# A change to a kernel

A Trainium2 kernel in Tile. Each change is traced through the code before it is run; then its result is given, and at the end why.

## The inputs

From the reference program:

~~~python
D_MODEL = 1024
BATCH = 1
SEQ = 512
DEPTH = 1
CHUNK = 64
PLE_DIM = 256
EPS = 1e-6
D_SGU = 1024
SGU_BLOCK = 128
SGU_HEADS = 8
SGU_HEAD_DIM = D_SGU // SGU_HEADS
D_CONV = 1024
CONV_WIDTH = 31
D_POOL = 1024
POOL_WINDOWS = (2, 4, 8, 16)
POOL_GROUPS = len(POOL_WINDOWS)
POOL_GROUP_DIM = D_POOL // POOL_GROUPS
N_BRANCH = 3
D_IN = 2 * D_SGU + 2 * D_CONV + D_POOL + N_BRANCH * D_MODEL
SPLITS = (2 * D_SGU, 2 * D_SGU + 2 * D_CONV, 2 * D_SGU + 2 * D_CONV + D_POOL)
D_FF = -(-8 * D_MODEL // (3 * 256)) * 256
GDN_HEADS = 4
GDN_DK = 128
GDN_DV = 128
GDN_CONV = 4
ATT_HEADS = 8
ATT_DH = 64
ATT_BAND = 9
REL_CLIP = 128
D_FF_2 = 2816
FFN_CONV = 3
KEY_A = GDN_HEADS * GDN_DK
VAL_A = GDN_HEADS * GDN_DV
WIDTH_B = ATT_HEADS * ATT_DH
IN_SIZES = (KEY_A, KEY_A, VAL_A, VAL_A, GDN_HEADS, GDN_HEADS,
            WIDTH_B, WIDTH_B, WIDTH_B, D_MODEL, D_MODEL)
IN_SPLITS = tuple(sum(IN_SIZES[:i + 1]) for i in range(len(IN_SIZES) - 1))
D_IN_2 = sum(IN_SIZES)
def setup_inputs(seed=0):
    out = dict(first_inputs(seed))
    for name, value in second_inputs(seed + 1).items():
        if name != "x":
            out[name + "_2"] = value
    return out
def setup_inputs(seed=0):
    import zlib
    import numpy as np
    out = dict(_drawn_inputs(seed))
    spreads = {}
    factors = {'g_sgu_v': 3.12,
     'b_sgu_v': 8.0,
     'b_dw': 3.539,
     'b_conv_ln': 7.383,
     'norm_mix_w_2': 8.0,
     'gdn_norm_w_2': 8.0,
     'rel_bias_2': 3.293,
     'norm_ffn_w_2': 17.074,
     'conv_ffn_b_2': 18.206,
     'norm_final_w_2': 7.466}
    for name, (base, spread) in spreads.items():
        noise = np.random.default_rng([zlib.crc32(name.encode()), seed]).standard_normal(out[name].shape)
        drawn = base * np.exp(spread * noise) if base else spread * noise
        out[name] = __import__('jax').numpy.asarray(drawn.astype(out[name].dtype))
    for name, factor in factors.items():
        out[name] = (out[name] * factor).astype(out[name].dtype)
    return out
~~~

## The kernel

This version passes the check below. Parts that the changes do not touch are left out, as marked.

~~~python
from collections import deque
from contextlib import ExitStack
from itertools import cycle
import concourse.bass as bass
import concourse.tile as tile
from concourse import mybir
F32 = mybir.dt.float32
F32R = mybir.dt.float32r
I32 = mybir.dt.int32
AF = mybir.ActivationFunctionType
ALU = mybir.AluOpType
AX = mybir.AxisListType
P = 128
T = 512
D = 1024
NB = 8
NT = 4
DFF = 2816
NF = DFF // P
EPS = 1e-6
TAPS = 31
NEG = -1e30
DH_SCALE = 64 ** -0.5
DK_SCALE = 128 ** -0.5
VEC = {}
# ... lines 26 to 35 left out
NVEC = _col
def build(tc, d, out):
    nc = tc.nc
    root = ExitStack()
    act = nc.scalar
    dve = nc.vector
    pe = nc.tensor
    const = root.enter_context(tc.tile_pool(name="const", bufs=1))
    wp = root.enter_context(tc.tile_pool(name="wp", bufs=1))
    acts = root.enter_context(tc.tile_pool(name="acts", bufs=1))
    small = root.enter_context(tc.tile_pool(name="small", bufs=1))
    dram = root.enter_context(tc.tile_pool(name="dram", bufs=1, space=bass.MemoryType.DRAM))
    S = {}
    ALL = slice(0, T)
    HALVES = (slice(0, T // 2), slice(T // 2, T))
    vec = const.tile([P, NVEC], F32, name="vec")
    gin = const.tile([P, NB], F32, name="gin")
    ident = const.tile([P, P], F32, name="ident")
    ones = const.tile([P, P], F32, name="ones")
    def v(name, i=0):
        o, _ = VEC[name]
        return vec[:, o + i:o + i + 1]
    def blk(pool, tag, bufs, dt=F32, shape=(P, T)):
        return pool.tile(list(shape), dt, tag=tag, bufs=bufs, name=tag)
    def tmp():
        return blk(small, "t", 4)
    def sgt():
        return blk(small, "sg", 3)
    PS = {}
    def open_psum(name, banks):
        if PS:
            PS["stack"].close()
        PS["stack"] = ExitStack()
        PS["pool"] = PS["stack"].enter_context(
            tc.tile_pool(name=name, bufs=1, space=bass.MemoryType.PSUM, reuse_waits="tile"))
        PS["banks"] = banks
        PS["aux"] = "aux"
    def auxps(tag=None):
        tag = tag or PS["aux"]
        return PS["pool"].tile([P, T], F32, tag=tag, bufs=PS["banks"][tag], name=tag)
    def mmps():
        return auxps("mm")
    def acopy(o, i, scale=1.0):
        act.activation(out=o, in_=i, func=AF.Copy, scale=scale)
    def tt(o, a, b, op):
        dve.tensor_tensor(out=o, in0=a, in1=b, op=op)
    def ts(o, a, s1, s2, op0, op1=None):
        if op1 is None:
            dve.tensor_scalar(out=o, in0=a, scalar1=s1, scalar2=None, op0=op0)
        else:
            dve.tensor_scalar(out=o, in0=a, scalar1=s1, scalar2=s2, op0=op0, op1=op1)
    def stt(o, a, s, b, op0, op1):
        dve.scalar_tensor_tensor(out=o, in0=a, scalar=s, in1=b, op0=op0, op1=op1)
    def split(src, hi, lo):
        acopy(hi, src)
        tt(lo, src, hi.bitcast(F32), ALU.subtract)
    def split_scaled(src, g, hi, lo):
        acopy(hi, src, g)
        stt(lo, src, g, hi.bitcast(F32), ALU.mult, ALU.subtract)
    def pair(set_):
        if set_ == "A":
            return blk(acts, "xh", 8, F32R), blk(acts, "xl", 8, F32R)
        return blk(acts, "th", 8, F32R), blk(acts, "tl", 8, F32R)
    class Parts:
        def __init__(self, tiles):
            self.tiles = tiles
        def __getitem__(self, key):
            c = key[1]
            i = c.start // T
            return self.tiles[i][:, c.start - i * T:c.stop - i * T]
    def prep(src, hold=None):
        n = src.shape[-1]
        raw = wp.tile([P, D], F32, tag="raw", bufs=2, name="raw")
# ... lines 109 to 118 left out
        hi = wp.tile([P, D], F32R, tag="whi", bufs=4, name="whi")
        lo = wp.tile([P, D], F32R, tag="wlo", bufs=4, name="wlo")
        split(raw[:, :n], hi[:, :n], lo[:, :n])
        return hi, lo
    def mm3(ps, wh, wl, xh, xl, first, last):
        pe.matmul(ps, wh, xh, start=first, stop=False)
        pe.matmul(ps, wh, xl, start=False, stop=False)
        pe.matmul(ps, wl, xh, start=False, stop=last)
    def bcast_mid(ap2, n):
        return ap2.unsqueeze(1).to_broadcast([ap2.shape[0], n, ap2.shape[1]])
    def bcast_last(ap2, n):
        return ap2.unsqueeze(2).to_broadcast([ap2.shape[0], ap2.shape[1], n])
    def v3(ap2):
        return ap2.rearrange("p (b t) -> p b t", t=P)
    def rsqrt_small(m, shape, out=None, tag=""):
        it = small.tile(shape, I32, tag="rs_i" + tag, bufs=2, name="rs_i")
        y = small.tile(shape, F32, tag="rs_y" + tag, bufs=2, name="rs_y")
        t = small.tile(shape, F32, tag="rs_t" + tag, bufs=2, name="rs_t")
# ... lines 137 to 149 left out
    def rstd_tm(sqs, scale, c=ALL, out=None, tag=""):
        b0, b1 = c.start // P, c.stop // P
        ps = auxps()
        for b in range(b0, b1):
            for i, s in enumerate(sqs):
                pe.matmul(ps[:, b - b0:b - b0 + 1], s[:, b * P:(b + 1) * P], ones[:, 0:1],
                          start=(i == 0), stop=(i == len(sqs) - 1))
        m = small.tile([P, b1 - b0], F32, tag="rs_m" + tag, bufs=2, name="rs_m")
        ts(m, ps[:, :b1 - b0], scale, EPS, ALU.mult, ALU.add)
        return rsqrt_small(m, [P, b1 - b0], out, tag)
    def rowcast(y):
        nb = y.shape[1]
        dg = blk(*S["dg"])
        tt(v3(dg)[:, :nb], bcast_mid(ident, nb), bcast_last(y, P), ALU.mult)
        r = auxps()
        pe.matmul(r[:, :nb * P], ones, dg[:, :nb * P], start=True, stop=True)
        return r[:, :nb * P]
    class SqSum:
        def __init__(self):
            self.acc = None
            self.last = []
        def add(self, src, c=ALL, last=False):
            sq = blk(small, "sq", 3)
            act.activation(out=sq[:, c], in_=src, func=AF.Square)
            if last:
                self.last = [sq]
            elif self.acc is None:
                assert c == ALL
                self.acc = sq
            else:
                tt(self.acc[:, c], self.acc[:, c], sq[:, c], ALU.add)
        def parts(self):
            return [self.acc] + self.last
    steps = []
    bgq = deque()
    def step(fn, chunk=None, bg=2400, hold=None):
        steps.append((chunk, fn, bg, hold))
    def emit():
# ... lines 188 to 191 left out
        LA = 2
# ... lines 193 to 210 left out
    def flush_bg():
        while bgq:
            bgq.popleft()[1]()
    def kchunks(kb):
        kmax = 8 if kb <= 8 else -(-kb // (-(-kb // 8)))
        return [(k0, min(kb, k0 + kmax)) for k0 in range(0, kb, kmax)]
    def linear(name, nbs, kb, xs, consume, bg=2400, tag="mm"):
        for n in nbs:
            st = {}
            for k0, k1 in kchunks(kb):
                def fn(wh, wl, n=n, k0=k0, k1=k1, st=st):
                    if k0 == 0:
                        st["ps"] = auxps(tag)
                    for k in range(k0, k1):
                        xh, xl = xs(k)
                        w = slice((k - k0) * P, (k - k0 + 1) * P)
                        mm3(st["ps"], wh[:, w], wl[:, w], xh, xl, k == 0, k == kb - 1)
                    if k1 == kb:
                        consume(n, st["ps"], ALL)
                step(fn, d[name][n][:, k0 * P:k1 * P], bg)
    def linear_halves(name, nbs, kb, xs, consume, then=None, hold=None):
        held = {}
        for hf, c in enumerate(HALVES):
            order = [(n, k) for n in nbs for k in kchunks(kb)]
            if hf:
                order.sort(key=lambda nk: nk[1])
            for n, (k0, k1) in order:
                def body(n=n, k0=k0, k1=k1, c=c):
                    if k0 == 0:
                        held[n, "ps"] = mmps()
                    ps = held[n, "ps"][:, :T // 2]
                    wh, wl = held[n, k0]
                    for k in range(k0, k1):
                        xh, xl = xs(k)
                        w = slice((k - k0) * P, (k - k0 + 1) * P)
                        mm3(ps, wh[:, w], wl[:, w], xh[:, c], xl[:, c], k == 0, k == kb - 1)
                    if k1 == kb:
                        consume(n, ps, c)
                if hf == 0:
                    def fn(wh, wl, n=n, k0=k0, body=body):
                        held[n, k0] = (wh, wl)
                        body()
                    step(fn, d[name][n][:, k0 * P:k1 * P], hold=hold and hold(n, k0))
                else:
                    step(body)
            if then is not None:
                step(lambda c=c: then(c))
    def linear_tm(name, halves, kb, xs, consume, tag2, between=None):
        for hf in halves:
# ... lines 260 to 262 left out
            for k0, k1 in zip(cuts, cuts[1:]):
                def fn(wh, wl, hf=hf, k0=k0, k1=k1, st=st):
# ... lines 265 to 275 left out
                    if k1 == kb:
                        for tb in range(NT):
                            consume(hf, tb, st["ps"][tb])
                step(fn, d[name][hf][:, k0 * T:k1 * T])
                if between is not None and (hf, k1) == (0, 6):
                    step(between)
    def xa(k):
        return S["A"][k]
    def xb(k):
        return S["B"][k]
    def to_dram(name, src):
        t = dram.tile([P, T], F32, tag=name, name=name)
        nc.sync.dma_start(t, src)
        return t
# ... lines 290 to 292 left out
    def begin():
        open_psum("ps1", {"mm": 5, "aux": 3})
        p1 = S["p1"] = st1.enter_context(tc.tile_pool(name="p1", bufs=1, reuse_waits="tile"))
        nc.sync.dma_start(gin, d["gin"])
        dve.memset(ones, 1.0)
        act.activation(out=small.tile([P, 1], F32, name="warm"), in_=ones[:, :1], func=AF.Gelu_apprx_tanh)
        warm = auxps()
# ... lines 300 to 307 left out
    def x_first(k):
        for i in range(len(S["B"]), min(k + 2, NB)):
            hi, lo = pair("B")
            split_scaled(S["h"][i], gin[:, i:i + 1], hi, lo)
            S["B"].append((hi, lo))
            for n in ((1, 2) if i == 0 else (i + 2,) if i + 2 < NB else ()):
                nc.scalar.dma_start(S["h"][n], d["xT"][n])
        return S["B"][k]
    step(begin)
    def begin2():
        p1 = S["p1"]
        nc.scalar.dma_start(ident, d["ident"])
        for k in range(NB):
            x_first(k)
        ss = SqSum()
        for n in range(NB):
            ss.add(S["h"][n])
        S["Rtm"] = small.tile([P, NT], F32, tag="Rtm", bufs=2, name="Rtm")
        dve.tensor_copy(S["Rtm"], rstd_tm(ss.parts(), 1.0 / D))
        r = blk(small, "R", 1)
        acopy(r, rowcast(S["Rtm"]))
        for n in range(NB):
            t = tmp()
# ... lines 331 to 335 left out
        S["wsT"] = p1.tile([P, 8, P], F32, name="wsT")
        S["bs"] = p1.tile([P, 8, P], F32, name="bs")
# ... lines 338 to 346 left out
    def sgu_v(hf, tb, ps):
        t = blk(S["p1"], "vm", 8)
        act.activation(out=t, in_=ps, func=AF.Gelu_apprx_tanh, scale=S["Rtm"][:, tb:tb + 1])
        S["v"][tb][hf] = t
    linear_tm("w_sv", range(2), 8, x_first, sgu_v, "aux", begin2)
    def sgu_ln():
        mv = small.tile([P, NT, 2], F32, tag="mv", bufs=1, name="mv")
        for tb in range(NT):
            st = small.tile([P, 2, dve.BN_STATS_DIM], F32, tag="bst", bufs=2, name="bst")
            for hf in range(2):
                dve.bn_stats(out=st[:, hf, :], in_=S["v"][tb][hf])
            dve.bn_aggr(out=mv[:, tb, :], in_=st)
        m = small.tile([P, NT], F32, tag="rs_m", bufs=2, name="rs_m")
        ts(m, mv[:, :, 1], EPS, None, ALU.add)
# ... lines 361 to 367 left out
        S["B"] = [None] * NB
    step(sgu_ln)
    def conv_gate(n, ps, c):
        S["csig"] = sgt()
        act.activation(out=S["csig"], in_=ps, func=AF.Sigmoid)
    def conv_a(n, ps, c):
# ... lines 374 to 376 left out
        def first():
            act.activation(out=acc, in_=h, func=AF.Identity, scale=v("w_dw", n * TAPS + TAPS - 1),
                           bias=v("b_dw", n))
        bgq.append((0, first))
        for s in range(1, TAPS):
            def tap(s=s):
                stt(acc[:, s:], h[:, :T - s], v("w_dw", n * TAPS + TAPS - 1 - s), acc[:, s:],
                    ALU.mult, ALU.add)
            bgq.append((640, tap))
        if n == 1:
            def sum0():
                S["cs"] = blk(S["p1"], "cs", 1)
                tt(S["cs"], S["cv"][0], S["cv"][1], ALU.add)
            bgq.append((600, sum0))
        elif n > 1:
            bgq.append((600, lambda: tt(S["cs"], S["cs"], acc, ALU.add)))
    def conv_ln():
        flush_bg()
        mu = auxps()
        pe.matmul(mu, ones, S["cs"], start=True, stop=True)
        ss = SqSum()
        for n in range(NB):
            stt(S["cv"][n], mu, -1.0 / D, S["cv"][n], ALU.mult, ALU.add)
            ss.add(S["cv"][n])
        r = rowcast(rstd_tm(ss.parts(), 1.0 / D))
        for n in range(NB):
            tt(S["cv"][n], S["cv"][n], r, ALU.mult)
# ... lines 404 to 419 left out
    def gate(n, ps, c):
        S["sig"] = sgt()
        act.activation(out=S["sig"], in_=ps, func=AF.Sigmoid)
    S["mg"] = [None] * NB
    def br_a(n, ps, c):
        S["mg"][n] = blk(S["p1"], "vm", 8)
        tt(S["mg"][n], ps, S["sig"], ALU.mult)
    S["pl"] = {}
    def pool_z(n, ps, c):
        gi = n // 2
        w = 2 << gi
        z = blk(S["p1"], "z", 2)
        acopy(z, ps)
        s = z
        for k in range(gi + 1):
            sh = 1 << k
            ns = blk(S["p1"], "s", 2)
            tt(ns[:, sh:], s[:, sh:], s[:, :T - sh], ALU.add)
            acopy(ns[:, :sh], s[:, :sh])
            s = ns
        o, _ = VEC["rec"]
        pl = tmp()
        stt(pl[:, w - 1:], s[:, w - 1:], 1.0 / w, z[:, w - 1:], ALU.mult, ALU.subtract)
        tt(pl[:, :w - 1], s[:, :w - 1], vec[:, o:o + w - 1], ALU.mult)
        tt(pl[:, :w - 1], pl[:, :w - 1], z[:, :w - 1], ALU.subtract)
        hi = blk(S["p1"], "ph", 4, F32R)
        lo = blk(S["p1"], "plo", 4, F32R)
        split(pl, hi, lo)
        S["pl"][n] = (hi, lo)
    def pool_mm(n, ps, c):
        hi, lo = pair("B")
        split_scaled(ps, v("s_pool", n), hi, lo)
        S["B"][n] = (hi, lo)
    def br_c(n, ps, c):
        t = tmp()
        tt(t, ps, S["sig"], ALU.mult)
        tt(S["mg"][n], S["mg"][n], t, ALU.add)
    def pmm(gi):
        return [("w_pool", 2 * gi + i, 2, lambda k, gi=gi: S["pl"][2 * gi + k], pool_mm) for i in range(2)]
    seq = [("w_su", n, 8, xa, sgu_u) for n in range(NB)]
    z = [("w_z", n, 8, xa, pool_z) for n in range(NB)]
    for n in range(NB):
        if n == NB - 1:
            seq += z[0:4]
        seq += [("w_g0", n, 8, xa, gate), ("w_sgu_out", n, 8, xb, br_a)]
    seq += pmm(0) + z[4:6] + pmm(1) + z[6:8] + pmm(2) + [("w_g2", 0, 8, xa, gate)] + pmm(3)
    for n in range(NB):
        if n:
            seq += [("w_g2", n, 8, xa, gate)]
        seq += [("w_pool_out", n, 8, xb, br_c)]
    conv_at = (0, 5, 9, 13, 17, 36, 40, 44)
    for i, (name, n, kb, xs, consume) in enumerate(seq):
        if i in conv_at:
            linear("w_cg", [conv_at.index(i)], 8, xa, conv_gate)
            linear("w_ca", [conv_at.index(i)], 8, xa, conv_a)
        linear(name, [n], kb, xs, consume)
    step(conv_ln)
    S["sg1"] = [None] * NB
    def gate1(n, ps, c):
        S["sg1"][n] = blk(S["p1"], *(("hc", 2), ("z", 2), ("s", 2), ("ph", 4))[n // 2])
        act.activation(out=S["sg1"][n], in_=ps, func=AF.Sigmoid)
    def conv_split():
        for n in range(NB):
            hi, lo = pair("B")
            split(S["cv"][n], hi, lo)
            S["B"][n] = (hi, lo)
    step(conv_split)
    linear("w_g1", range(NB), 8, xa, gate1)
    def br_b(n, ps, c):
        if n == 0:
            S["A"] = [None] * NB
        t = tmp()
        tt(t, ps, S["sg1"][n], ALU.mult)
        tt(t, t, S["mg"][n], ALU.add)
        hi, lo = pair("A")
        split(t, hi, lo)
        S["A"][n] = (hi, lo)
    linear("w_conv_out", range(NB), 8, xb, br_b)
    def load_h():
        st1.close()
        S["hp"] = hp.enter_context(tc.tile_pool(name="hp", bufs=1, reuse_waits="tile"))
        S["pf"] = st2.enter_context(tc.tile_pool(name="pf", bufs=1, reuse_waits="tile"))
        S["dg"] = (S["pf"], "dg", 1)
        for n in range(NB):
            S["h"][n] = blk(S["hp"], "h", 8)
            nc.scalar.dma_start(S["h"][n], d["xT"][n])
        S["p"] = []
        for k in range(2):
            t = tmp()
            nc.scalar.dma_start(t, d["pT"][k])
            hi, lo = blk(S["pf"], "fh", 14, F32R), blk(S["pf"], "fh", 14, F32R)
            split(t, hi, lo)
            S["p"].append((hi, lo))
    step(load_h)
    def post(gname, new):
        def fn(n, ps, c):
            if n == 0:
                S["y"] = {}
                S["ss"] = SqSum()
            if n not in S["y"]:
                S["y"][n] = new()
            acopy(S["y"][n][:, c], ps, v(gname, n))
            S["ss"].add(ps, c)
        return fn
    w_out_post = post("g_mix_post", lambda: blk(S["pf"], "fh", 14))
    S["R"] = None
    def to_ffn(c):
        r = rowcast(rstd_tm(S["ss"].parts(), 1.0 / D, c))
        if c.start == 0:
            S["B"] = [pair("B") for _ in range(NB)]
            S["R"] = blk(small, "R", 1)
            S["ss2"] = SqSum()
            S["ss2"].acc = blk(small, "sq", 3)
        for n in range(NB):
            y, h = S["y"][n][:, c], S["h"][n][:, c]
            tt(y, y, r, ALU.mult)
            tt(h, h, y, ALU.add)
            hi, lo = S["B"][n]
            split_scaled(h, v("g_ffn_pre", n), hi[:, c], lo[:, c])
        for n in range(NB):
            h = S["h"][n][:, c]
            if n == 0:
                act.activation(out=S["ss2"].acc[:, c], in_=h, func=AF.Square)
            else:
                S["ss2"].add(h, c)
        acopy(S["R"][:, c], rowcast(rstd_tm(S["ss2"].parts(), 1.0 / D, c)))
        if c.start:
            S["f"] = [None] * NF
            S["sigs"] = {}
    linear("w_out", range(5), 8, xa, w_out_post)
    linear_halves("w_out", range(5, NB), 8, xa, w_out_post, to_ffn,
                  hold=lambda n, k0: lambda: blk(S["pf"], "fl", 14, F32R))
    S["pd"] = [None] * NB
    def ple_p(n, ps, c):
        t = tmp()
        acopy(t, ps)
        S["pd"][n] = to_dram(f"pd{n}", t)
    linear("w_ple", range(NB), 2, lambda k: S["p"][k], ple_p)
    def f_pair(j, set_):
        if j >= 8:
            return blk(S["pf"], "fh", 14, F32R), blk(S["pf"], "fl", 14, F32R)
        return pair(set_)
    def f_in(n, ps, c):
        R = S["R"][:, c]
        j = n % NF
        if n < NF:
            if j not in S["sigs"]:
                S["sigs"][j] = sgt()
            t = S["sigs"][j][:, c]
            tt(t, ps, R, ALU.mult)
            act.activation(out=t, in_=t, func=AF.Silu)
            tt(t, t, R, ALU.mult)
        else:
            t = tmp()[:, c]
            tt(t, ps, S["sigs"][j][:, c], ALU.mult)
            if S["f"][j] is None:
                S["f"][j] = f_pair(j, "A")
            hi, lo = S["f"][j]
            split(t, hi[:, c], lo[:, c])
    order = [n for j in range(NF) for n in (j, NF + j)]
    linear_halves("w_ffn_in", order[:3], 8, xb, f_in)
    linear("w_ffn_in", order[3:], 8, xb, f_in)
    ffn_post = post("g_ffn_post", lambda: blk(acts, "th", 8))
    S["xd"] = [None] * NB
    def to_ple(c):
        r = rowcast(rstd_tm(S["ss"].parts(), 1.0 / D, c))
        if c.start == 0:
            S["A"] = [pair("A") for _ in range(NB)]
        for n in range(NB):
            y, h = S["y"][n][:, c], S["h"][n][:, c]
            tt(y, y, r, ALU.mult)
            tt(h, h, y, ALU.add)
            hi, lo = S["A"][n]
            split(h, hi[:, c], lo[:, c])
    def hold_ffn(n, k0):
        return (lambda: blk(acts, "tl", 8, F32R)) if n == NB - 1 and k0 < 16 else None
    linear("w_ffn_out", range(NB - 2), NF, lambda k: S["f"][k], ffn_post)
    linear_halves("w_ffn_out", [NB - 2, NB - 1], NF, lambda k: S["f"][k], ffn_post, to_ple, hold_ffn)
    def ple_gate(n, ps, c):
        if n == 0 and c.start == 0:
            S["B"] = [None] * NB
            S["pw"] = {}
            S["ss"] = SqSum()
            S["ss"].acc = blk(small, "sq", 3)
        if n not in S["pw"]:
            S["pw"][n] = blk(S["pf"], "fh", 14)
            nc.sync.dma_start(S["pw"][n], S["pd"][n])
            S["B"][n] = pair("B")
        pw = S["pw"][n][:, c]
        sg = sgt()[:, c]
        act.activation(out=sg, in_=ps, func=AF.Sigmoid)
        h = S["h"][n][:, c]
        tt(sg, sg, pw, ALU.mult)
        tt(h, h, sg, ALU.add)
        hi, lo = S["B"][n]
        split_scaled(h, v("norm_mix_w_2", n), hi[:, c], lo[:, c])
        if n == 0:
            act.activation(out=S["ss"].acc[:, c], in_=h, func=AF.Square)
        else:
            S["ss"].add(h, c)
        if c.stop == T:
            S["xd"][n] = to_dram(f"xd{n}", S["h"][n])
    linear_halves("w_ple_gate", range(3), 8, xa, ple_gate)
    linear("w_ple_gate", range(3, NB), 8, xa, ple_gate)
    st3 = ExitStack()
    def to_second():
        st2.close()
        hp.close()
        open_psum("ps2", {"mm": 2, "g0": 2, "g1": 2, "att": 2})
        PS["aux"] = "g0"
        p = S["p2"] = st3.enter_context(tc.tile_pool(name="p2", bufs=1, reuse_waits="tile"))
        S["dg"] = (p, "GY0", 1)
        S["Rtm"] = small.tile([P, NT], F32, tag="Rtm", bufs=2, name="Rtm")
        dve.tensor_copy(S["Rtm"], rstd_tm(S["ss"].parts(), 1.0 / D))
        S["R"] = blk(small, "R", 1)
        acopy(S["R"], rowcast(S["Rtm"]))
        S["gm"] = p.tile([P, 10, P], F32, name="gm")
        nc.scalar.dma_start(S["gm"], d["gm"])
        S["at"] = [None] * 8
        S["vb"] = [None] * NT
        S["A"] = [pair("A") for _ in range(4)] + [None] * 4
        for ap in sum(S["A"][:4], ()):
            dve.memset(ap[:, :1].bitcast(F32), 0.0)
    step(to_second)
    S["g"] = [None] * 12
    S["l2"] = [None] * 4
    S["gd"] = {}
    def gdn_small(wh, wl):
        PS["aux"] = "g0"
        w16 = S["p2"].tile([P, NB, 16], F32R, name="w16")
        for i, w in enumerate((wh, wl)):
            acopy(w16[:, :, 8 * i:8 * i + 8], w[:, :64].rearrange("p (k e) -> p k e", e=8))
        ps16 = auxps()
        for k in range(NB):
            xh, xl = xb(k)
            pe.matmul(ps16[:16], w16[:, k, :], xh, start=(k == 0), stop=False)
            pe.matmul(ps16[:16], w16[:, k, :], xl, start=False, stop=(k == NB - 1))
        r16 = blk(S["p2"], "GY0", 1)
        acopy(r16[:16], ps16[:16])
        sel = S["p2"].tile([16, 8], F32, name="sel")
        tt(sel, ident[:16, 0:8], ident[:16, 8:16], ALU.add)
        ps = auxps()
        for tb in range(NT):
            pe.matmul(ps[:, tb * 8:tb * 8 + 8], r16[:16, tb * P:(tb + 1) * P], sel, start=True, stop=True)
        G = S["gd"]
        def sm(name, e=4):
            G[name] = S["p2"].tile([P, NT, e], F32, name="gs_" + name)
            return G[name]
        def vv(name):
            o, _ = VEC[name]
            return vec[:, o:o + 16].rearrange("p (b e) -> p b e", e=4)
        pv = sm("pv", 8)
        tt(pv, ps[:, :32].rearrange("p (b e) -> p b e", e=8), bcast_last(S["Rtm"], 8), ALU.mult)
        beta, u, l, dd, g = (sm(x) for x in ("beta", "u", "l", "d", "g"))
        e, z = pv[:, :, 0:4], pv[:, :, 4:8]
        act.activation(out=beta, in_=e, func=AF.Sigmoid)
        tt(z, z, vv("dt_bias_2"), ALU.add)
        stt(e, z, -1.0, z, ALU.mult, ALU.min)
        act.activation(out=e, in_=e, func=AF.Exp)
        ts(u, e, 2.0, None, ALU.add)
        dve.reciprocal(out=u, in_=u)
        tt(u, u, e, ALU.mult)
        tt(dd, u, u, ALU.mult)
        ts(l, dd, 1.0 / 19, None, ALU.mult)
        for c in range(17, 1, -2):
            stt(l, l, 1.0 / c, dd, ALU.add, ALU.mult)
        stt(l, l, 1.0, u, ALU.add, ALU.mult)
        ts(l, l, 2.0, None, ALU.mult)
        stt(l, z, 0.0, l, ALU.max, ALU.add)
        act.activation(out=e, in_=vv("a_log_2"), func=AF.Exp)
        stt(g, l, -1.0, e, ALU.mult, ALU.mult)
        gm = S["gm"]
        pc = auxps()
        gf = g.rearrange("p b e -> p (b e)")
        pe.matmul(pc[:, 0:16], gm[:, 0, :], gf, start=True, stop=True)
        pe.matmul(pc[:, 16:32], ones[:P // 2, :], gf[:P // 2], start=True, stop=True)
        pg = pc[:, 0:16].rearrange("p (b e) -> p b e", e=4)
        Gc, nG, bg, off = (sm(x) for x in ("Gc", "nG", "bg", "off"))
        dve.tensor_copy(Gc, pg)
        ts(nG, pg, -1.0, None, ALU.mult)
        dve.tensor_copy(off, pc[:, 16:32].rearrange("p (b e) -> p b e", e=4))
        tt(bg, Gc, off, ALU.add)
        act.activation(out=bg, in_=bg, func=AF.Exp)
        stt(bg, bg, -1.0, beta, ALU.mult, ALU.mult)
    def gdn_qkv(n, ps, c):
        w = lambda k: v("conv_qkv_w_2", n * 4 + k)
        u = tmp()
        tt(u, ps, S["R"], ALU.mult)
        t = S["g"][n] = blk(S["p2"], "g", 9)
        acopy(t, u, w(3))
        for s in range(1, 4):
            stt(t[:, s:], u[:, :T - s], w(3 - s), t[:, s:], ALU.mult, ALU.add)
        act.activation(out=t, in_=t, func=AF.Silu)
        if n < 4:
            PS["aux"] = f"g{n % 2}"
            sq = blk(S["p2"], f"GZt{n % 2}", 1)
            act.activation(out=sq, in_=t, func=AF.Square)
            y = S["l2"][n] = small.tile([P, NT], F32, name=f"l2_{n}")
            rstd_tm([sq], 1.0, out=y, tag=str(n % 2))
            ts(y, y, DK_SCALE, None, ALU.mult)
    S["zd"] = [None] * 4
    def za(n, ps, c):
        t = sgt()
        tt(t, ps, S["R"], ALU.mult)
        act.activation(out=t, in_=t, func=AF.Silu)
        S["zd"][n] = to_dram(f"zd{n}", t)
    HB = [slice(b * P, (b + 1) * P) for b in range(NT)]
    def gdn_tools(hd):
        PS["aux"] = f"g{hd % 2}"
        def gt(name):
            return blk(S["p2"], f"G{name}{hd % 2}", 1)
        def col(t, b):
            return t[:, b, hd:hd + 1]
        def flip(dst, src):
            ps = auxps()
            for b in range(NT):
                pe.transpose(ps[:, HB[b]], src[:, HB[b]], ident)
            acopy(dst, ps)
        return gt, col, flip
    def sq_norm(hd, x, scale, by=None):
        ss = small.tile([P, NT], F32, tag=f"ss{hd % 2}", bufs=1, name="ss")
        sq = blk(S["p2"], f"Gdec{hd % 2}", 1)
        for b in range(NT):
            act.activation(out=sq[:, HB[b]], in_=x[:, HB[b]], func=AF.Square, accum_out=ss[:, b:b + 1])
        if by is None:
            ts(ss, ss, scale, EPS, ALU.mult, ALU.add)
            return rsqrt_small(ss, [P, NT], tag=str(hd % 2))
        stt(ss, ss, scale, by, ALU.mult, ALU.mult)
        tt(ss, ss, by, ALU.mult)
        ts(ss, ss, EPS, None, ALU.add)
        y = rsqrt_small(ss, [P, NT], tag=str(hd % 2))
        tt(y, y, by, ALU.mult)
        return y
    def gdn_first(hd):
        G, gm = S["gd"], S["gm"]
        q, k, vf = S["g"][hd], S["g"][4 + hd], S["g"][8 + hd]
        B = HB
        gt, col, flip = gdn_tools(hd)
        gb = auxps()
        for b in range(NT):
            pe.matmul(gb[:, B[b]], col(G["g"], b).to_broadcast([P, P]), gm[:, 0, :], start=True, stop=True)
        gam = gt("gam")
        for b in range(NT):
            act.activation(out=gam[:, B[b]], in_=gb[:, B[b]], func=AF.Exp, bias=col(G["off"], b))
        km, vm = gt("km"), gt("vm")
        flip(km, k)
        s = sq_norm(hd, km, 1.0)
        bk, bgk, bv = (small.tile([P, NT], F32, tag=f"{x}{hd % 2}", bufs=1, name=x) for x in ("bk", "bgk", "bv"))
        tt(bv, G["beta"][:, :, hd], s, ALU.mult)
        tt(bk, bv, s, ALU.mult)
        tt(bgk, G["bg"][:, :, hd], s, ALU.mult)
        tt(bgk, bgk, s, ALU.mult)
        gl = small.tile([P, NT], F32, tag=f"gl{hd % 2}", bufs=1, name="gl")
        dve.tensor_copy(gl, v3(gam)[:, :, P - 1])
        kds = small.tile([P, NT], F32, tag=f"kds{hd % 2}", bufs=1, name="kds")
        tt(kds, v3(gb)[:, :, P - 1], G["Gc"][:, :, hd], ALU.subtract)
        act.activation(out=kds, in_=kds, func=AF.Exp)
        dec, dect = gt("dec"), gt("dect")
        stt(v3(dec), v3(gb), -1.0, bcast_mid(gm[:, 1, :], NT), ALU.mult, ALU.add)
        tt(v3(dect), v3(gb), bcast_mid(gm[:, 2, :], NT), ALU.add)
        for b in range(NT):
            act.activation(out=dec[:, B[b]], in_=dec[:, B[b]], func=AF.Exp, bias=col(G["Gc"], b))
        kk = auxps()
        for b in range(NT):
            pe.matmul(kk[:, B[b]], k[:, B[b]], k[:, B[b]], start=True, stop=True)
        for b in range(NT):
            stt(dec[:, B[b]], kk[:, B[b]], bk[:, b:b + 1], dec[:, B[b]], ALU.mult, ALU.mult)
        for b in range(NT):
            act.activation(out=dect[:, B[b]], in_=dect[:, B[b]], func=AF.Exp, bias=col(G["nG"], b))
        kq = auxps()
        for b in range(NT):
            pe.matmul(kq[:, B[b]], k[:, B[b]], q[:, B[b]], start=True, stop=True)
        tt(dect, kq, dect, ALU.mult)
        tt(q, q, gam, ALU.mult)
        flip(vm, vf)
        G[hd] = (dec, dect, gl, kds, km, vm, bgk, bv)
    def gdn_second(hd):
        G, gm = S["gd"], S["gm"]
        q = S["g"][hd]
        B = HB
        gt, col, flip = gdn_tools(hd)
        A, PT, gl, kds, km, vm, bgk, bv = G[hd]
        Z, Zt = gt("Z"), gt("Zt")
        tt(v3(Zt), v3(A), bcast_mid(gm[:, 3, :], NT), ALU.mult)
        tt(v3(Zt), v3(Zt), bcast_mid(ident, NT), ALU.add)
        flip(Z, Zt)
        for lv in range(5):
            yp = auxps()
            for b in range(NT):
                pe.matmul(yp[:, B[b]], A[:, B[b]], Z[:, B[b]], start=True, stop=True)
            Y = gt("Y")
            tt(v3(Y), v3(yp), bcast_mid(gm[:, 4 + lv, :], NT), ALU.mult)
            zp = auxps()
            for b in range(NT):
                pe.matmul(zp[:, B[b]], Zt[:, B[b]], Y[:, B[b]], start=True, stop=True)
# ... lines 815 to 819 left out
        for b in range(NT):
            pe.transpose(v3(tp)[lo, b, lo], v3(Z)[lo, b, lo], ident[lo, lo])
        acopy(v3(Zt)[lo, :, lo], v3(tp)[lo, :, lo])
        yp, zp, Y = auxps(), auxps(), gt("Y")
        for b in range(NT):
            pe.matmul(v3(yp)[lo, b, hi], v3(A)[hi, b, lo], v3(Z)[hi, b, hi], start=True, stop=True)
        dve.tensor_copy(v3(Y)[lo, :, hi], v3(yp)[lo, :, hi])
        for b in range(NT):
            pe.matmul(v3(zp)[lo, b, hi], v3(Zt)[lo, b, lo], v3(Y)[lo, b, hi], start=True, stop=True)
        ts(v3(Z)[lo, :, hi], v3(zp)[lo, :, hi], -1.0, None, ALU.mult)
        Zw = gt("Y")
        for b in range(NT):
            ts(Zw[:, B[b]], Z[:, B[b]], bgk[:, b:b + 1], None, ALU.mult)
            acopy(Z[:, B[b]], Z[:, B[b]], bv[:, b:b + 1])
        wt = auxps()
        for b in range(NT):
            pe.matmul(wt[:, B[b]], km[:, B[b]], Zw[:, B[b]], start=True, stop=True)
        wT = gt("Zt")
        acopy(wT, wt)
        st = None
        W = gt("dec")
        o = gt("gam")
        for b in range(NT):
# ... lines 843 to 846 left out
            u, us, sn = W[:, B[0]], W[:, B[1]], W[:, B[2 + b % 2]]
            dve.tensor_copy(u, pu[:, :P])
            if b < NT - 1:
                acopy(us, pu[:, :P], kds[:, b:b + 1])
                psn = auxps()
                pe.matmul(psn[:, :P], km[:, B[b]], us, start=True, stop=True)
                if b:
                    stt(sn, st, gl[:, b:b + 1], psn[:, :P], ALU.mult, ALU.add)
                else:
                    dve.tensor_copy(sn, psn[:, :P])
            po = auxps()
            pe.matmul(po[:, :P], PT[:, B[b]], u, start=True, stop=(b == 0))
            if b:
                pe.matmul(po[:, :P], q[:, B[b]], st, start=False, stop=True)
            acopy(o[:, B[b]], po[:, :P])
            st = sn
        y = sq_norm(hd, o, 1.0 / P, by=S["l2"][hd])
        for b in range(NT):
            acopy(o[:, B[b]], o[:, B[b]], y[:, b:b + 1])
        zt = gt("Y")
        nc.sync.dma_start(zt, S["zd"][hd])
# ... lines 868 to 872 left out
    def att_qk(n, ps, c):
        S["at"][n] = blk(acts, "xh" if n < 4 else "xl", 8)
        tt(S["at"][n], ps, S["R"], ALU.mult)
    def att_v(hf, tb, ps):
        S["vb"][tb] = blk(S["p2"], "at", 4)
        acopy(S["vb"][tb], ps, S["Rtm"][:, tb:tb + 1])
    def attention():
        st = {}
        def scores(h, qb):
# ... lines 882 to 892 left out
            nm = small.tile([P, 1], F32, tag="nm", bufs=2, name="nm")
            sm = small.tile([P, 1], F32, tag="sm", bufs=2, name="sm")
            dve.reduce_max(out=nm, in_=z[:, :n], axis=AX.X, negate=True)
            act.activation(out=z[:, :n], in_=z[:, :n], func=AF.Exp, bias=nm, accum_out=sm)
            dve.reciprocal(out=sm, in_=sm)
            ts(z[:, :n], z[:, :n], sm, None, ALU.mult)
            return z
        def values(h, qb, z):
# ... lines 901 to 904 left out
            pt = auxps("att")
            for kb in range(qb + 1):
                c = slice(kb * P, (kb + 1) * P)
                pe.transpose(pt[:, c], z[:, c], ident)
            pT = blk(S["p2"], "ap", 2)
            acopy(pT[:, :n], pt[:, :n])
            po = auxps("att")
            for kb in range(qb + 1):
                pe.matmul(po[pr, :P], S["vb"][kb][:, h * 64:(h + 1) * 64],
                          pT[:, kb * P:(kb + 1) * P], start=(kb == 0), stop=(kb == qb))
            acopy(st["ao"][pr, qb * P:n], po[pr, :P])
            if h % 2 == 1 and qb == NT - 1:
                hi, lo = S["A"][4 + h // 2] = pair("A")
                split(st["ao"], hi, lo)
        prev = None
        for h in range(8):
            for qb in range(NT):
                z = scores(h, qb)
                if prev is not None:
                    values(*prev)
                prev = (h, qb, z)
        values(*prev)
    S["sd"] = [None] * 16
    def gates2(n, ps, c):
        t = sgt()
        tt(t, ps, S["R"], ALU.mult)
        S["sd"][n] = to_dram(f"sd{n}", t)
    def gdn_qkv_steps(hd):
        linear("w_qkv", [hd, 4 + hd, 8 + hd], 8, xb, gdn_qkv)
    def gdn_steps(hd):
        gdn_qkv_steps(hd)
        step(lambda: gdn_first(hd))
        step(lambda: gdn_second(hd))
    linear("w_za", range(4), 8, xb, za)
    step(gdn_small, d["w_ba"][0])
    gdn_steps(0)
    gdn_steps(1)
    for n in range(8):
        linear("w_qkb", [n], 8, xb, att_qk, tag="mm" if n % 4 < 2 else "att")
    linear_tm("w_vb", range(1), 8, xb, att_v, "att")
    step(attention)
    gdn_steps(2)
    gdn_steps(3)
    linear("w_gab", range(16), 8, xb, gates2)
    def load_gate(i):
        sg = blk(S["p2"], "g", 9)
        nc.sync.dma_start(sg, S["sd"][i])
        act.activation(out=sg, in_=sg, func=AF.Sigmoid)
        return sg
    def mix_a(n, ps, c):
        sg = load_gate(n)
        S["mx"] = blk(S["p2"], "g", 9)
        tt(S["mx"], ps, sg, ALU.mult)
    def mix_b(n, ps, c):
        if n == 0:
            S["B"] = [None] * NB
        sg = load_gate(8 + n)
        tt(sg, ps, sg, ALU.mult)
        tt(sg, sg, S["mx"], ALU.add)
        hi, lo = pair("B")
        split(sg, hi, lo)
        S["B"][n] = (hi, lo)
    for n in range(NB):
        linear("w_branch_a", [n], 4, xa, mix_a)
        linear("w_branch_b", [n], 4, lambda k: S["A"][4 + k], mix_b, tag="att")
    hp2 = ExitStack()
    st4 = ExitStack()
    def reload_x():
        st3.close()
        open_psum("ps3", {"mm": 5, "aux": 3})
        S["hp"] = hp2.enter_context(tc.tile_pool(name="hp2", bufs=1, reuse_waits="tile"))
        S["pf"] = st4.enter_context(tc.tile_pool(name="pf2", bufs=1, reuse_waits="tile"))
        for n in range(NB):
            S["h"][n] = blk(S["hp"], "h", 8)
            nc.scalar.dma_start(S["h"][n], S["xd"][n])
        S["dg"] = (S["pf"], "dg", 1)
        S["ss"] = SqSum()
        S["A"] = [None] * NB
        S["f"] = [None] * NF
    step(reload_x)
    def resid(n, ps, c):
        h = S["h"][n][:, c]
        tt(h, ps, h, ALU.add)
        S["ss"].add(h, c, last=(n == NB - 1))
    def resid_split(n, ps, c):
        h = S["h"][n]
        tt(h, ps, h, ALU.add)
        hi, lo = pair("A")
        split_scaled(h, v("norm_ffn_w_2", n), hi, lo)
        S["A"][n] = (hi, lo)
        S["ss"].add(h)
    linear("w_out_2", range(NB), 8, xb, resid_split)
    def up_rows():
        S["R"] = blk(small, "R", 1)
        acopy(S["R"], rowcast(rstd_tm(S["ss"].parts(), 1.0 / D)))
        S["ss"] = SqSum()
    step(up_rows)
    def u_in(n, ps, c):
        w = lambda k: v("conv_ffn_w_2", n * 3 + k)
        u = tmp()
        tt(u, ps, S["R"], ALU.mult)
        t = sgt() if n < NF else tmp()
        act.activation(out=t, in_=u, func=AF.Identity, scale=w(2), bias=v("conv_ffn_b_2", n))
        for s in (1, 2):
            stt(t[:, s:], u[:, :T - s], w(2 - s), t[:, s:], ALU.mult, ALU.add)
        if n < NF:
            S["sig"] = t
            act.activation(out=t, in_=t, func=AF.Silu)
        else:
            tt(t, t, S["sig"], ALU.mult)
            hi, lo = S["f"][n - NF] = f_pair(n - NF, "B")
            split(t, hi, lo)
    linear("w_up_2", order, 8, xa, u_in)
    def finish(c):
        if c.start == 0:
            S["o"] = [tmp() if n % 2 else blk(acts, ("xh", "xl")[n // 2 % 2], 8) for n in range(NB)]
        r = rowcast(rstd_tm(S["ss"].parts(), 1.0 / D, c))
        for n in range(NB):
            t = S["o"][n][:, c]
            stt(t, S["h"][n][:, c], v("norm_final_w_2", n), r, ALU.mult, ALU.mult)
            (nc.sync if n % 2 == 0 else nc.scalar).dma_start(out[n][:, c], t)
        if c.start:
            st4.close()
            hp2.close()
    def hold_last(n, k0):
        tags = cycle(("xh", "xl"))
        return (lambda: blk(acts, next(tags), 8, F32R)) if n == NB - 1 else None
    linear("w_down_2", range(NB - 2), NF, lambda k: S["f"][k], resid)
    linear_halves("w_down_2", [NB - 2, NB - 1], NF, lambda k: S["f"][k], resid, finish, hold_last)
    emit()
    PS["stack"].close()
    root.close()
def _pack(w):
    import numpy as np
    k, n = w.shape
    return np.ascontiguousarray(
        w.reshape(k // P, P, n // P, P).transpose(2, 1, 0, 3).reshape(n // P, P, k))
def _pack_tm(w):
    import numpy as np
    k, n = w.shape
    return np.ascontiguousarray(
        w.reshape(k // P, P, n // T, T).transpose(2, 1, 0, 3).reshape(n // T, P, k // P * T))
def layout(inputs):
    import numpy as np
    g = {k: np.asarray(a) for k, a in inputs.items()}
    a = {}
    a["xT"] = np.ascontiguousarray(g["x"][0].T).reshape(NB, P, T)
    a["pT"] = np.ascontiguousarray(g["p"][0, 0].T).reshape(2, P, T)
    w = g["w_in"][0]
    a["w_su"] = _pack(w[:, 0:1024])
    a["w_sv"] = _pack_tm(w[:, 1024:2048])
    a["w_ca"] = _pack(w[:, 2048:3072])
    a["w_cg"] = _pack(w[:, 3072:4096])
    a["w_z"] = _pack(w[:, 4096:5120])
    a["w_g0"] = _pack(w[:, 5120:6144])
    a["w_g1"] = _pack(w[:, 6144:7168])
    a["w_g2"] = _pack(w[:, 7168:8192])
    for n in ("w_sgu_out", "w_conv_out", "w_pool_out", "w_out", "w_ffn_in", "w_ffn_out", "w_ple", "w_ple_gate"):
        a[n] = _pack(g[n][0])
    a["w_pool"] = np.concatenate([_pack(g["w_pool"][0, i]) for i in range(4)], axis=0)
    w = g["w_in_2"][0]
    a["w_qkv"] = _pack(w[:, 0:1536])
    a["w_za"] = _pack(w[:, 1536:2048])
    a["w_ba"] = np.ascontiguousarray(
        w[:, 2048:2056].reshape(NB, P, 8).transpose(1, 0, 2)).reshape(1, P, 64)
    a["w_qkb"] = _pack(w[:, 2056:3080])
    a["w_vb"] = _pack_tm(w[:, 3080:3592])
    a["w_gab"] = _pack(w[:, 3592:5640])
    a["w_branch_a"] = _pack(g["w_branch_a_2"][0])
    a["w_branch_b"] = _pack(g["w_branch_b_2"][0])
    a["w_out_2"] = _pack(g["w_out_2"][0])
    a["w_up_2"] = _pack(g["w_up_2"][0])
    a["w_down_2"] = _pack(g["w_down_2"][0])
    vec = np.zeros((P, NVEC), np.float32)
    def put(name, x):
        o, n = VEC[name]
        vec[:, o:o + n] = x
    for n in ("b_dw", "g_conv_ln", "b_conv_ln", "s_pool", "g_mix_post", "g_ffn_pre", "g_ffn_post",
              "norm_mix_w_2", "gdn_norm_w_2", "norm_ffn_w_2", "conv_ffn_b_2"):
        put(n, g[n][0].reshape(-1, P).T)
    put("norm_final_w_2", g["norm_final_w_2"].reshape(-1, P).T)
    put("w_dw", g["w_dw"][0, :, 0, :].reshape(TAPS, NB, P).transpose(2, 1, 0).reshape(P, NB * TAPS))
    put("conv_qkv_w_2", g["conv_qkv_w_2"][0].reshape(4, 12, P).transpose(2, 1, 0).reshape(P, 48))
    put("conv_ffn_w_2", g["conv_ffn_w_2"][0].reshape(3, 44, P).transpose(2, 1, 0).reshape(P, 132))
    put("a_log_2", np.tile(g["a_log_2"][0], 4)[None, :])
    put("dt_bias_2", np.tile(g["dt_bias_2"][0], 4)[None, :])
    put("rec", (1.0 / np.arange(1, 17, dtype=np.float32))[None, :])
    a["vec"] = vec
    a["gin"] = np.ascontiguousarray(g["g_mix_pre"][0].reshape(-1, P).T)
    a["wsT"] = np.ascontiguousarray(g["w_sgu_s"][0].transpose(2, 0, 1))
    a["bs"] = np.ascontiguousarray(np.broadcast_to(g["b_sgu_s"][0][None], (P, 8, P)))
# ... lines 1096 to 1114 left out
def program(nc, arrays):
    args = {
        name: nc.dram_tensor(f"in_{name}", a.shape, mybir.dt.from_np(a.dtype), kind="ExternalInput").ap()
        for name, a in arrays.items()
    }
    out = nc.dram_tensor("out_0", (NB, P, T), F32, kind="ExternalOutput").ap()
    with tile.TileContext(nc) as tc:
        build(tc, args, out)
def kernel(**inputs):
    import numpy as np
    import concourse.bacc as bacc
    from concourse.bass_utils import run_bass_kernel_spmd
    arrays = layout(inputs)
    nc = bacc.Bacc("TRN2", target_bir_lowering=False, num_devices=1)
    program(nc, arrays)
    r = run_bass_kernel_spmd(nc, [{f"in_{k}": a for k, a in arrays.items()}], core_ids=[0])
    y = r.results[0]["out_0"].reshape(D, T)
    return np.ascontiguousarray(y.T).reshape(1, T, D)
~~~

## The check

Each version is built for the chip and then run in the instruction-level simulator with its race detector on. The run must end, and the outputs must be finite and agree with the reference within bounds. A version can fail by a data race, a semaphore race, a deadlock, NaN or inf, wrong values, a read of memory that it has not written, or a refusal by the build. The simulator fills memory that was never written with NaN and refuses most reads of bytes that still belong to an earlier tile. Tile gives a tile its slot at its first write; tiles of one tag take their slots in the order in which the code first writes them, while other ready work may be reordered; a deadlock over slots is found when the kernel is built. The race detector takes semaphore waits and drains, with what follows from them, as order. Queue order serves between TensorE's matmuls and transposes, except in the row-tile case below; on another engine it does not order a compute instruction's write after an earlier compute instruction's read, whatever the distance. It also counts as data races, when nothing orders them, two engines on one PSUM bank and 32-partition quadrant, reads included; two matmuls from different row tiles of one tiling mode into one bank and quadrant; and two Pool instructions in which different Q7 cores both read or both write the same 16 partitions, the cores being counted from each operand's start partition. A wait on an engine's compute instruction covers its earlier compute instructions. Most reads of SBUF or PSUM bytes last written under another tensor's name are refused, padding included.

## Change 1, to the kernel above

~~~diff
--- before.py
+++ after.py
@@ -542,7 +542,7 @@
                 act.activation(out=S["ss2"].acc[:, c], in_=h, func=AF.Square)
             else:
                 S["ss2"].add(h, c)
-        acopy(S["R"][:, c], rowcast(rstd_tm(S["ss2"].parts(), 1.0 / D, c)))
+        S["R_todo"] = lambda: acopy(S["R"][:, c], rowcast(rstd_tm(S["ss2"].parts(), 1.0 / D, c)))
         if c.start:
             S["f"] = [None] * NF
             S["sigs"] = {}
@@ -559,7 +559,12 @@
         if j >= 8:
             return blk(S["pf"], "fh", 14, F32R), blk(S["pf"], "fl", 14, F32R)
         return pair(set_)
+    def rows_due():
+        if S["R_todo"]:
+            S["R_todo"]()
+            S["R_todo"] = None
     def f_in(n, ps, c):
+        rows_due()
         R = S["R"][:, c]
         j = n % NF
         if n < NF:
@@ -629,10 +634,12 @@
         PS["aux"] = "g0"
         p = S["p2"] = st3.enter_context(tc.tile_pool(name="p2", bufs=1, reuse_waits="tile"))
         S["dg"] = (p, "GY0", 1)
-        S["Rtm"] = small.tile([P, NT], F32, tag="Rtm", bufs=2, name="Rtm")
-        dve.tensor_copy(S["Rtm"], rstd_tm(S["ss"].parts(), 1.0 / D))
-        S["R"] = blk(small, "R", 1)
-        acopy(S["R"], rowcast(S["Rtm"]))
+        def rows():
+            S["Rtm"] = small.tile([P, NT], F32, tag="Rtm", bufs=2, name="Rtm")
+            rstd_tm(S["ss"].parts(), 1.0 / D, out=S["Rtm"])
+            S["R"] = blk(small, "R", 1)
+            acopy(S["R"], rowcast(S["Rtm"]))
+        S["R_todo"] = rows
         S["gm"] = p.tile([P, 10, P], F32, name="gm")
         nc.scalar.dma_start(S["gm"], d["gm"])
         S["at"] = [None] * 8
@@ -719,6 +726,7 @@
             ts(y, y, DK_SCALE, None, ALU.mult)
     S["zd"] = [None] * 4
     def za(n, ps, c):
+        rows_due()
         t = sgt()
         tt(t, ps, S["R"], ALU.mult)
         act.activation(out=t, in_=t, func=AF.Silu)
@@ -994,12 +1002,11 @@
         S["A"][n] = (hi, lo)
         S["ss"].add(h)
     linear("w_out_2", range(NB), 8, xb, resid_split)
-    def up_rows():
-        S["R"] = blk(small, "R", 1)
-        acopy(S["R"], rowcast(rstd_tm(S["ss"].parts(), 1.0 / D)))
-        S["ss"] = SqSum()
-    step(up_rows)
     def u_in(n, ps, c):
+        if n == 0:
+            S["R"] = blk(small, "R", 1)
+            acopy(S["R"], rowcast(rstd_tm(S["ss"].parts(), 1.0 / D)))
+            S["ss"] = SqSum()
         w = lambda k: v("conv_ffn_w_2", n * 3 + k)
         u = tmp()
         tt(u, ps, S["R"], ALU.mult)
~~~

### Trace

1. The diff, hunk by hunk.
 a. `to_ffn`: the `acopy(S["R"][:, c], rowcast(...))` becomes a lambda in `S["R_todo"]`. It touches tag "R" (1 buffer, [128, 512] F32), tag "sq", "dg" in `pf`, the "rs_*" tags and two "aux" PSUM tiles.
 b. New `rows_due()` runs `S["R_todo"]` once and sets it to None. `f_in` calls it before `R = S["R"][:, c]`.
 c. `to_second`: the Rtm and R writes become closure `rows`, stored in `S["R_todo"]`. Rtm is now passed as `out=` to `rstd_tm`, replacing a `tensor_copy`.
 d. `za` calls `rows_due()` first.
 e. Step `up_rows` is removed. Its body runs inside `u_in` when `n == 0`.

2. Hunk a: how often is the slot `S["R_todo"]` assigned, and does each closure run? `linear_halves("w_out", range(5, NB), 8, xa, w_out_post, to_ffn, ...)` walks `HALVES`, which are `slice(0, 256)` and `slice(256, 512)`. The order of steps added is: three bodies for half 0 (n = 5, 6, 7), `step(lambda c=c: then(c))` with c = 0:256, three bodies for half 1, then the same step with c = 256:512. So `to_ffn` runs twice.

3. First trip, c = 0:256. `S["R"] = blk(small, "R", 1)` creates the new R tile, and creation writes nothing. `S["ss2"].acc[:, 0:256]` is formed from eight squares. Formerly `acopy` wrote R[:, 0:256] here. Now the last act on R is the assignment `S["R_todo"] = lambda: acopy(S["R"][:, c], ...)`, where `c` is this call's argument, so the closure holds 0:256.

4. Between the trips the steps are the half 1 bodies of w_out. Their consumer is `post`'s `fn`, whose printed lines do `acopy(S["y"][n][:, c], ...)` and `S["ss"].add(ps, c)`. Neither calls `rows_due`. The calls to it are in `f_in` and `za` only, both of whose steps are appended later. `emit` is partly left out, so the exact interleaving with `bgq` work is not visible. However, every printed `bgq.append` comes from the convolution functions, and `conv_ln` calls `flush_bg()` earlier. Nothing printed can run the first closure in this gap.

5. Second trip, c = 256:512. `S["R_todo"]` is assigned again with no test of its old value. The closure for 0:256 is lost; the new one computes `rstd_tm(..., c)` over blocks b0 = 2, b1 = 4 and writes R[:, 256:512]. Then `S["f"]` and `S["sigs"]` are set.

6. Do the following steps rescue the first half? `linear("w_ple", range(NB), 2, ..., ple_p)` uses `tmp`, `acopy` and `to_dram`; it does not touch R or `S["R_todo"]`. Next is `linear_halves("w_ffn_in", order[:3], 8, xb, f_in)`, with order[:3] = [0, 22, 1].

7. First `f_in` trip: n = 0, c = 0:256. `rows_due()` finds the closure for 256:512, runs it, and R[:, 256:512] is written; the slot becomes None. Then `R = S["R"][:, 0:256]` and `tt(t, ps, R, ALU.mult)` read columns 0 to 255. Under this tile, the only writer of those columns was the discarded closure. The suspicion therefore stays open and becomes a fault: 256 columns on 128 partitions are read with no write before them.

8. What do those bytes hold? Tag "R" has one buffer, and `begin2` earlier wrote a whole [128, 512] tile there with `acopy(r, rowcast(S["Rtm"]))`. The new tile takes that slot at its first write, which is the write of columns 256:512. Columns 0:256 still hold the earlier tile's values, so the simulator refuses the read rather than letting stale numbers through. The values would be finite, but the refusal precedes any comparison. No data race is needed: the read has no producer in this tile to wait for.

9. Could the build stop first, by slots? The R tile does get a first write in step 7, so it gets a slot, and `begin2`'s tile has no printed reader left waiting on anything later. `ss2.acc`, one of three "sq" buffers, now lives across w_ple, but `ple_p` takes no "sq". The next taker is `ffn_post`, after all w_ffn_in steps. In ps1 the "mm" tag has 5 banks and the halves hold 3; `rstd_tm` and `rowcast` take two "aux" of 3. No cycle appears there.

10. Hunks c and d. `to_second` is one step and `rows` is assigned once; by then `f_in` has emptied the slot. The first step after it that consumes is `za` with n = 0, whose `rows_due()` writes Rtm and R before `tt(t, ps, S["R"], ALU.mult)`. `gdn_small` reads `S["Rtm"]` and follows all four w_za steps. `PS["aux"]` is still "g0", with 2 banks; `S["dg"]` is GY0, whose next user, `r16` in `gdn_small`, comes later. `out=S["Rtm"]` goes to `rsqrt_small(m, [P, 4], out, tag)`, partly left out, yet `gdn_qkv` already uses that argument as a filled result of the same shape. `S["ss"]` is not replaced until `reload_x`. This place closes.

11. Hunk e. `order[0]` is 0 and `linear` calls the consumer once per n with `ALL`, so R is written before the `tt` in the same call, and later n (22, 1, 23, ...) read it. `S["ss"]` is complete because `linear("w_out_2", ...)` precedes, and it is renewed before `resid` adds to it. The pending `ps` holds one "mm" bank of 5 while two "aux" of 3 serve the row work. This place closes too.

12. Weighing. The dropped half in `to_ffn` is certain on every schedule, because it is fixed by program order: two assignments and one call. It is met at the first w_ffn_in consumer, before the output can be compared. The other two moves hold. The forecast is a refused read of R[:, 0:256], bytes that still belong to the earlier R tile.

Verdict before the run: it reads memory that it has not written, or goes out of bounds (chance of passing: 2 in 100).

### Result

The version read memory that it had not written, or went out of bounds.

~~~text
RuntimeError: Attempt to read data for sbuf tensor R_4381 (id: 693) accessed memory that's potentially conflicting with
  - R_302 (line 59, 
~~~

## Trying a fix

Steps 5 to 8 found it: `R_4381` is the tile of `to_ffn`, whose 0:256 closure was overwritten; `R_302`, likely `begin2`'s, still owns those bytes. The message is cut after "(line 59, ". One deferred closure must cover all columns, set once both halves of `ss2` exist.

~~~diff
--- before.py
+++ after.py
@@ -543,6 +543,6 @@
             else:
                 S["ss2"].add(h, c)
-        S["R_todo"] = lambda: acopy(S["R"][:, c], rowcast(rstd_tm(S["ss2"].parts(), 1.0 / D, c)))
         if c.start:
+            S["R_todo"] = lambda: acopy(S["R"], rowcast(rstd_tm(S["ss2"].parts(), 1.0 / D)))
             S["f"] = [None] * NF
             S["sigs"] = {}
~~~

The first `f_in` now writes all 512 columns of R before reading any, from a sum that both trips of `to_ffn` have completed. The full-width row work has the form `u_in` uses: two "aux" tiles of 3 and one "dg" tile. No "sq" user intervenes while `ss2.acc` waits. The main risk is a fault in the moved `za` or `u_in` row work, which the first refusal could have hidden. Chance of passing: 90 in 100.

The patched version passed the check.

The run confirms that R is now whole before the first `f_in` reads it, in the simulator; the patched version was not run on a chip. The patch cures the fault. It gives up the half-by-half R: columns 0:256 now wait for the squares of 256:512. "One deferred closure must cover all columns" is too strong: one closure per half, both run before their reads, would also write them.

## Why change 1 failed

The deciding rule, that most reads of bytes belonging to an earlier tile are refused, comes from the check's description and the message. Before the change, each trip of `to_ffn` wrote its own half of R at once, ahead of any `f_in`.

A chip would be harmed too: by the code, nothing writes the new row factors for the first 256 columns, so the multiply would take whatever the slot held (not run).

The trace in hindsight. Steps 2 to 7 decided it. Recounting confirms the halves, `b0 = 2, b1 = 4`, and `order[:3]` = [0, 22, 1]. Step 9 overstates one count: with `kb` = 8 there is one chunk, so each w_ffn_in body takes one "mm" bank and consumes it in the same body, and the halves need not hold 3 at once; its conclusion is unaffected.

Step 4 rested partly on the left-out lines of `emit`, step 8 on those of `begin2`, and step 10 on those of `rsqrt_small`; the first two agree with the message's pair of R tiles, and the patched version, which keeps the `out=S["Rtm"]` call, bears out the third in the simulator. The same pass settles the doubts of steps 9 to 11 on slots and on the moved `up_rows` body there.

To carry over. When a write is deferred into a stored closure, count how often the storing line runs before the first call that consumes it; if it runs once per half, the work for every half must still be done before the first read of its columns. One way is one entry per half, each run before the reads of its columns. Another is to let the entry that remains write every column, and to run it after the inputs of all halves are complete.
